# A change to a kernel

A Trainium2 kernel in raw Bass. Each change is traced through the code before it is run; then its result is given, and at the end why.

## The inputs

From the reference program:

~~~python
D_MODEL = 1024
BATCH = 1
SEQ = 1024
DEPTH = 1
GRID_W = 64
HEAD_DIM = 64
D_MIX = D_MODEL
A_HEADS = 8
A_KV_HEADS = 2
B_HEADS = 8
A_WIDTH = A_HEADS * HEAD_DIM
A_KV_WIDTH = A_KV_HEADS * HEAD_DIM
B_WIDTH = B_HEADS * HEAD_DIM
SPLITS = (A_WIDTH, A_KV_WIDTH, A_KV_WIDTH, A_WIDTH, B_WIDTH, B_WIDTH, B_WIDTH, B_WIDTH)
D_IN = sum(SPLITS)
Q_BLOCK = 128
AXIS_DIM = HEAD_DIM // 2
ROPE_PAIRS = AXIS_DIM // 2
ROPE_THETA = 10000.0
NA_KH = 8
NA_KW = 16
NA_COL_BLOCK = 16
NA_BAND = NA_COL_BLOCK + NA_KW
EPS = 1e-6
D_DN = 512
DN_HEADS = 4
DN_HEAD_DIM = 128
CONV_WIDTH = 4
CHUNK = 64
D_ATT = 512
ATT_HEADS = 8
ATT_HEAD_DIM = 64
DILATED_PATTERNS = ((128, 1), (512, 4), (2048, 16))
N_BUCKETS = 32
MAX_DISTANCE = 2048
D_MIX_2 = D_DN + D_ATT
D_IN_2 = 4 * D_DN + 2 * DN_HEADS + 4 * D_ATT
_drawn_inputs = setup_inputs
def setup_inputs(seed=0):
    out = dict(first_inputs(seed))
    for name, value in second_inputs(seed + 1).items():
        if name != "x":
            out[name + "_2"] = value
    return out
def setup_inputs(seed=0):
    import zlib
    import numpy as np
    out = dict(_drawn_inputs(seed))
    spreads = {}
    factors = {'norm_gain': 8.0,
     'q_norm_a': 8.0,
     'k_norm_a': 8.0,
     'na_rpb': 8.0,
     'q_norm_w_2': 8.0,
     'k_norm_w_2': 8.0,
     'rel_bias_2': 3.013}
    for name, (base, spread) in spreads.items():
        noise = np.random.default_rng([zlib.crc32(name.encode()), seed]).standard_normal(out[name].shape)
        drawn = base * np.exp(spread * noise) if base else spread * noise
        out[name] = __import__('jax').numpy.asarray(drawn.astype(out[name].dtype))
    for name, factor in factors.items():
        out[name] = (out[name] * factor).astype(out[name].dtype)
    return out
~~~

## The kernel

This version passes the check below. Parts that the changes do not touch are left out, as marked.

~~~python
from contextlib import ExitStack
import numpy as np
import concourse.bass as bass
from concourse import mybir
F32 = mybir.dt.float32
F32R = mybir.dt.float32r
ACT = mybir.ActivationFunctionType
ALU = mybir.AluOpType
AX = mybir.AxisListType
P = 128
SEQ = 1024
NT = SEQ // P
D = 1024
KT = D // P
HD = 64
# ... lines 16 to 21 left out
GRID_W, ROWS = 64, 16
# ... lines 23 to 30 left out
ATT_HEADS = 8
# ... lines 32 to 37 left out
        self.nc, self.ctx, self.owned, self.side = nc, ctx, [], side
# ... lines 39 to 44 left out
    def sb(self, name, shape, dt=F32):
        return self.ctx.enter_context(self.nc.sbuf_tensor(name, shape, dt, side=self.side))
    def psum(self, name, shape=(P, 8, 512)):
        return self.ctx.enter_context(self.nc.psum_tensor(name, list(shape), F32))
    def sem(self, name):
        self.owned.append(self.nc.alloc_semaphore(name))
        return self.owned[-1]
    def sems(self, name, n):
        return [self.sem(f"{name}{i}") for i in range(n)]
def rows(ap, t, c0=0, c1=None):
# ... lines 55 to 59 left out
class Turner:
    def __init__(self, nc, k, tag, h, ident, hT_hi, hT_lo, ps, banks, h_ready):
        self.nc, self.ident, self.ps, self.banks = nc, ident, ps, banks
# ... lines 63 to 83 left out
    def split_lo(self, dve, t):
        for half in range(2):
            dve.wait_ge(self.hi_ready, 2 * t + half + 1)
            self.nc.vector.tensor_tensor(self.part(t, half, self.hT_lo),
                                         self.ps[:, self.banks[half], :].rearrange("p (k c) -> p k c", k=4),
                                         self.part(t, half, self.hT_hi).bitcast(F32),
                                         ALU.subtract).then_inc(self.lo_ready, 1)
class Norm(Turner):
    def __init__(self, nc, k, tag, x_dram, gain_dram, ident, hT_hi, hT_lo, ps, x_ring, h_ring, gain):
        super().__init__(nc, k, tag, lambda t: h_ring[t % 2], ident, hT_hi, hT_lo, ps, (6, 7), k.sem(tag + "h_ready"))
# ... lines 94 to 137 left out
        self.col0, self.width, self.by, self.chan, self.dst = col0, width, by, chan, dst
        self.spill, self.at, self.silu, self.scale = spill, at, silu, scale
        self.before = before
# ... lines 141 to 143 left out
class Projection:
    RING = 3
    LAG = 3
    def __init__(self, nc, k, tag, w_dram, chunks, hT_hi, hT_lo, ps, norm, more=0, banks=(0, 1, 2, 3, 4, 5)):
        self.norm, self.banks = norm, banks
        self.nc, self.w_dram, self.chunks, self.hi, self.lo, self.ps = nc, w_dram, chunks, hT_hi, hT_lo, ps
# ... lines 150 to 178 left out
    def load_half(self, sp, h):
        ch, kt = self.chunks[0], KT // 2
        src = self.w_dram[h * kt * P:(h + 1) * kt * P, ch.col0:ch.col0 + ch.total].rearrange("(k p) n -> p k n", p=P)
        sp.dma_start(self.raw[:, h * kt:(h + 1) * kt, 0:ch.total], src).then_inc(self.w_loaded if h else self.half_loaded, 16)
    def load_quarter(self, sp, q):
        ch, kt = self.chunks[0], KT // 4
        src = self.w_dram[q * kt * P:(q + 1) * kt * P, ch.col0:ch.col0 + ch.total].rearrange("(k p) n -> p k n", p=P)
        sp.dma_start(self.raw[:, q * kt:(q + 1) * kt, 0:ch.total], src).then_inc(self.w_loaded if q == 3 else self.quarters_loaded, 16)
    def load(self, sp, c):
# ... lines 188 to 190 left out
        src = self.w_dram[:, ch.col0:ch.col0 + ch.total].rearrange("(k p) n -> p k n", p=P)
        sp.dma_start(self.raw[:, :, 0:ch.total], src).then_inc(self.w_loaded, 16)
# ... lines 193 to 198 left out
    def sync(self, sp, also=None):
# ... lines 200 to 209 left out
    def split_hi(self, act, c):
# ... lines 211 to 216 left out
        self.nc.scalar.copy(self.w_hi[:, c % 2, :, 0:w], self.raw[:, :, 0:w]).then_inc(self.w_hi_ready, 1)
    def split_half_hi(self, act, h):
        kt = slice(h * KT // 2, (h + 1) * KT // 2)
        act.wait_ge(self.w_loaded if h else self.half_loaded, 16)
        self.nc.scalar.copy(self.w_hi[:, 0, kt, :], self.raw[:, kt, :]).then_inc(self.w_hi_ready, 1)
    def split_half_lo(self, dve, h):
        kt = slice(h * KT // 2, (h + 1) * KT // 2)
        dve.wait_ge(self.w_hi_ready, h + 1)
        self.nc.vector.tensor_tensor(self.w_lo[:, 0, kt, :], self.raw[:, kt, :], self.w_hi[:, 0, kt, :].bitcast(F32),
                                     ALU.subtract).then_inc(self.w_lo_ready, 1)
    def split_lo(self, eng, ops, c):
        w = self.chunks[c].total
        eng.wait_ge(self.w_hi_ready, c + self.halves)
        ops.tensor_tensor(self.w_lo[:, c % 2, :, 0:w], self.raw[:, :, 0:w],
                                     self.w_hi[:, c % 2, :, 0:w].bitcast(F32), ALU.subtract).then_inc(self.w_lo_ready, 1)
# ... lines 232 to 234 left out
    def multiply(self, pe, c, j, between=None):
# ... lines 236 to 243 left out
        for kt in range(KT):
# ... lines 245 to 247 left out
            if ch.chan:
                tile, half = j // 2, j % 2
                cols, toks = slice(tile * P, (tile + 1) * P), slice(half * 512, half * 512 + 512)
# ... lines 251 to 266 left out
    def empty(self, eng, by, c, j):
        ch, n = self.chunks[c], self.number[c, j]
        eng.wait_ge(self.job_done, n + 1)
        src = self.ps[:, self.bank(n), 0:512 if ch.chan else ch.width]
        if ch.spill is not None:
# ... lines 272 to 274 left out
            dst = self.stage[:, m % self.RING, 0:ch.width]
        else:
            if ch.before is not None:
                ch.before(eng, j)
            dst = ch.dst(j)
# ... lines 280 to 337 left out
class QueryTurns:
    def __init__(self, nc, g, k, ps, bank):
        self.nc, self.g, self.ps, self.bank = nc, g, ps, bank
        self.units = [(t, h) for t in range(NT) for h in range(A_HEADS)]
        self.hi = k.sb("a_q_hi", [P, 2, 4 * P], F32R)
        self.lo = k.sb("a_q_lo", [P, 2, 4 * P], F32R)
        self.twice = k.sb("a_q_twice", [P, 2, 4, 2, HD])
        self.doubled = k.sem("a_q_doubled")
# ... lines 346 to 348 left out
        self.scores_ready = k.sem("a_scores_ready")
    def double(self, pool, grp):
        t, h = self.units[4 * grp]
        if grp >= 2:
            pool.wait_ge(self.transposed, grp - 1)
        src = self.g.qkv_a[:, t, h * HD:(h + 4) * HD].rearrange("p (h d) -> p h d", d=HD)
        self.nc.gpsimd.tensor_copy(self.twice[:, grp % 2, :, :, :],
                                   src.unsqueeze(2).to_broadcast([P, 4, 2, HD])).then_inc(self.doubled, 1)
    def turn(self, pe, grp):
        pe.wait_ge(self.doubled, grp + 1)
# ... lines 359 to 364 left out
    def high(self, act, grp):
        act.wait_ge(self.transposed, grp + 1)
        if grp >= 2:
            act.wait_ge(self.scores_ready, 4 * (grp - 1))
        self.nc.scalar.copy(self.hi[:, grp % 2, :], self.ps[:, self.bank, :]).then_inc(self.hi_ready, 1)
    def low(self, dve, grp):
        dve.wait_ge(self.hi_ready, grp + 1)
        self.nc.vector.tensor_tensor(self.lo[:, grp % 2, :], self.ps[:, self.bank, :], self.hi[:, grp % 2, :].bitcast(F32),
                                     ALU.subtract).then_inc(self.lo_ready, 1)
def project_1_part(nc, g, k, ps, hT_hi, hT_lo, q_turns):
# ... lines 375 to 408 left out
    def sync(sp):
        norm.load(sp, 0)
        norm.load_gain(sp)
        sp.dma_start(g.ident[:, :], g.ident_d).then_inc(g.ident_loaded, 16)
# ... lines 413 to 425 left out
        W = 4 * RIDX * NA_LINE
# ... lines 427 to 431 left out
    def gpsimd(pool):
        pr.gpsimd(pool, 2, KEYS_AT + 1)
        pool.wait_ge(roped, NT)
        for n in range(2 * A_KV):
# ... lines 436 to 438 left out
            src = qkv[:, 4 * half:4 * half + 4, 512 + kv * HD:512 + (kv + 1) * HD]
            nc.gpsimd.tensor_copy(k_twice[:, n % 2, :, :, :],
                                  src.unsqueeze(2).to_broadcast([P, 4, 2, HD])).then_inc(k_doubled, 1)
# ... lines 442 to 472 left out
    def vector(dve):
# ... lines 474 to 520 left out
        for n in range(2 * A_KV):
            kv, half = n // 2, n % 2
            dve.wait_ge(k_transposed, n + 1)
            both = g.kk[:, kv, half * 512:half * 512 + 512]
            step(nc.vector.tensor_copy(both, ps[:, 6 + n % 2, :]))
            lo = g.kk[HD:P, kv, half * 512:half * 512 + 512]
            nc.vector.tensor_tensor(lo, ps[HD:P, 6 + n % 2, :], lo.bitcast(F32), ALU.subtract).then_inc(kk_ready, 1)
# ... lines 528 to 531 left out
    part = Part(sync, gpsimd, tensor, scalar, vector, {"k_transposed": k_transposed, "kk_ready": kk_ready})
    part.projection = pr
    return part
def attention_a_part(nc, g, k, ps, q_turns, before, pt_aside, front):
# ... lines 536 to 539 left out
    q_hi, q_lo = q_turns.hi, q_turns.lo
    v = k.sb("a_v", [P, A_KV, NT, 2, HD], F32R)
    def prob(u):
        return g.tok[:, 4 * (u % 2):4 * (u % 2) + 4, 768:1024]
    pt_hi, pt_lo = ([k.sb(f"a_pt_{n}0", [P, NT, 4 * P], F32R)] + aside for n, aside in (("hi", pt_aside[0::2]), ("lo", pt_aside[1::2])))
# ... lines 545 to 549 left out
    q_lo_ready, scores_ready = q_turns.lo_ready, q_turns.scores_ready
# ... lines 551 to 580 left out
    def split_v(pool, kv):
        v0 = 640 + kv * HD
        src = g.qkv_a[:, :, v0:v0 + HD]
        nc.gpsimd.tensor_copy(v[:, kv, :, 0, :], src).then_inc(v_hi_ready, 1)
        pool.wait_ge(v_hi_ready, kv + 1)
        nc.gpsimd.tensor_tensor(v[:, kv, :, 1, :], src, v[:, kv, :, 0, :].bitcast(F32),
                                ALU.subtract).then_inc(v_lo_ready, 1)
# ... lines 588 to 601 left out
    def tensor(pe):
        def scores(u):
# ... lines 604 to 615 left out
            last.then_inc(scores_ready, 1)
# ... lines 617 to 668 left out
    def vector(dve):
        def row_max(u):
            dve.wait_ge(scores_ready, u + 1)
            s = ps[:, 2 * (u % 2):2 * (u % 2) + 2, :].rearrange("p b n -> p (b n)")
            nc.vector.tensor_reduce(stat[:, 0, u:u + 1], s, AX.X, ALU.max, negate=True).then_inc(max_ready, 1)
        def probs_low(u, half):
            grp, i = u // 4, u % 4
            dve.wait_ge(pt_hi_ready, 2 * u + half + 1)
            nc.vector.tensor_tensor(part(pt_lo, grp, half, i), ps[:, 4 + half, :].rearrange("p (c q) -> p c q", c=4),
                                    part(pt_hi, grp, half, i).bitcast(F32), ALU.subtract).then_inc(pt_lo_ready, 1)
# ... lines 679 to 683 left out
        def add_halves(grp):
# ... lines 685 to 689 left out
            both = ps[:, out_bank(grp), :].rearrange("p (h x d) -> p h d x", x=2, d=HD)
            nc.vector.tensor_reduce(halves_sum[:, grp % 2, :, :], both, AX.X, ALU.add).then_inc(halves_added, 1)
# ... lines 692 to 744 left out
def stage_first(nc, g, near):
    with ExitStack() as ctx:
        k = Kit(nc, ctx)
        ps = k.psum("f_ps")
# ... lines 749 to 763 left out
        def _(sp):
# ... lines 765 to 767 left out
        def _(pool):
# ... lines 769 to 771 left out
        def _(pe):
# ... lines 773 to 775 left out
        def _(act):
# ... lines 777 to 779 left out
        def _(dve):
# ... lines 781 to 783 left out
class NearFront:
    SLOTS = 4
    W = NA_KH * GRID_W
# ... lines 787 to 791 left out
        self.prob = k.sb("b_prob", [P, 2, self.W + 2 * GRID_W])
        self.prob_t = k.sb("b_prob_t", [P, 2, 5 * P])
        self.v = k.sb("b_v", [P, NT, 512])
        self.v_loaded = g.b_v_loaded
    def signals(self, k):
        self.zeroed = k.sem("b_zeroed")
        self.placed = k.sem("b_first_placed")
        self.high_ready = k.sem("b_first_high_ready")
        self.low_ready = k.sem("b_first_low_ready")
    def place(self, pool, u, placed, count):
        p, r = u // ROWS, u % ROWS
        for i in range(2):
            half = slice(i * HD, (i + 1) * HD)
            q = self.g.qbT[half, p, r * GRID_W:(r + 1) * GRID_W]
            hi = self.q_diag[half, u % self.SLOTS, 0, half]
            self.nc.gpsimd.tensor_copy(hi, q).then_inc(placed, 1)
            pool.wait_ge(placed, count + 2 * i + 1)
            self.nc.gpsimd.tensor_tensor(self.q_diag[half, u % self.SLOTS, 1, half], q, hi.bitcast(F32),
                                         ALU.subtract).then_inc(placed, 1)
# ... lines 811 to 824 left out
    def scalar(self, act):
        self.keys_high(0).then_inc(self.high_ready, 1)
    def vector(self, dve):
        dve.wait_ge(self.high_ready, 1)
        self.keys_low(0).then_inc(self.low_ready, 1)
def neighbourhood_part(nc, g, k, ps, w_hi, w_lo, front):
# ... lines 831 to 834 left out
    W = NA_KH * GRID_W
    v, v_loaded = front.v, front.v_loaded
    q_diag, k_hi, k_lo, prob, prob_t = front.q_diag, front.k_hi, front.k_lo, front.prob, front.prob_t
# ... lines 838 to 842 left out
    scores_ready = k.sem("b_scores_ready")
# ... lines 844 to 858 left out
    def send(sp, p, r0, r1):
        sp.wait_ge(out_stored, 2 * (ROWS * p + r1))
        for i in range(2):
            h = 2 * p + i
            dst = g.out_b[:, h * HD:(h + 1) * HD].rearrange("(r c) d -> c r d", c=GRID_W)[:, r0:r1, :]
            sp.dma_start(dst, out[i * HD:(i + 1) * HD, p % 2, r0:r1, :]).then_inc(pair_sent[p % 2], 16)
# ... lines 865 to 873 left out
    def gpsimd(pool):
        for u in range(front.SLOTS, n_units):
            pool.wait_ge(scores_ready, u - front.SLOTS + 1)
            front.place(pool, u, q_placed, 4 * (u - front.SLOTS))
    def tensor(pe, op):
        def scores(u):
# ... lines 880 to 887 left out
            hi, lo = (t[:, p % 2, r0 * GRID_W:r0 * GRID_W + W] for t in (k_hi, k_lo))
            nc.tensor.matmul(ps[:, u % 2, :], q_diag[:, u % 4, 0, :], hi, start=True, stop=False)
            nc.tensor.matmul(ps[:, u % 2, :], q_diag[:, u % 4, 0, :], lo, start=False, stop=False)
            nc.tensor.matmul(ps[:, u % 2, :], q_diag[:, u % 4, 1, :], hi, start=False, stop=True).then_inc(scores_ready, 1)
        def turn_probs(u):
            _, _, tiles, c0 = window(units[u][1])
# ... lines 894 to 905 left out
        def values(u):
            p, r = units[u]
            _, t0, tiles, _ = window(r)
# ... lines 909 to 932 left out
    def vector(dve):
        def bias_and_max(u):
            p, r = units[u]
            first = window(r)[0] - r + NA_KH - 1
            dve.wait_ge(scores_ready, u + 1)
# ... lines 938 to 977 left out
    def scalar(act):
# ... lines 979 to 983 left out
        def empty_first(u):
# ... lines 985 to 987 left out
            nc.scalar.copy(prob_t[:, u % 2, 0:2 * P], ps[:, 2 * (u % 2) + 2, 0:2 * P]).then_inc(pt_first_ready, 1)
        def empty_second(u):
            n = window(units[u][1])[2] - 2
            act.wait_ge(turned_second, u + 1)
            nc.scalar.copy(prob_t[:, u % 2, 2 * P:(2 + n) * P], ps[:, 2 * (u % 2) + 3, 0:n * P]).then_inc(pt_second_by[1], 1)
        def keys_high(p):
            if p >= 2:
                act.wait_ge(scores_ready, ROWS * (p - 1))
# ... lines 996 to 1010 left out
class WeightSplit:
    def __init__(self, nc, k, tag, w_dram, w_hi, w_lo, raw=None, other=None):
        self.nc, self.w_dram, self.hi, self.lo = nc, w_dram, w_hi, w_lo
# ... lines 1014 to 1022 left out
    def split_hi(self, eng, copy, kt):
        eng.wait_ge(self.loaded[kt % 2], 8 * self.counted + 16 * (kt // 2 + 1))
        copy(self.hi[:, kt, :], self.raw[:, kt % 2, :]).then_inc(self.hi_ready, 1)
    def split_lo(self, eng, ops, kt):
        eng.wait_ge(self.hi_ready, self.counted + kt + 1)
        ops.tensor_tensor(self.lo[:, kt, :], self.raw[:, kt % 2, :], self.hi[:, kt, :].bitcast(F32),
                                     ALU.subtract).then_inc(self.lo_ready, 1)
class OutProjection:
    def __init__(self, nc, k, tag, g, ps, w_hi, w_lo, mixed, mixed_ready, hi, lo, other=None):
        self.nc, self.g, self.ps, self.w_hi, self.w_lo = nc, g, ps, w_hi, w_lo
        self.mixed, self.mixed_ready = mixed, mixed_ready
        self.swaps = False
        self.hi, self.lo = hi, lo
# ... lines 1036 to 1041 left out
    def turn(self, pe, t):
        for half in range(2):
# ... lines 1044 to 1047 left out
            for j in range(4):
                c = 4 * half + j
                last = self.nc.tensor.transpose(self.ps[:, n % 4, j * P:(j + 1) * P],
                                                self.mixed[:, t % 2, c * P:(c + 1) * P], self.g.ident[:, :])
            last.then_inc(self.half_turned, 1)
    def multiply(self, pe, t):
        pe.wait_ge(self.lo_ready, self.counted + 2 * t + 2)
        for half in range(2):
# ... lines 1056 to 1058 left out
            cols = slice(half * 512, half * 512 + 512)
            for kt in range(KT):
                hi, lo = self.hi[:, t % 2, kt, :], self.lo[:, t % 2, kt, :]
                for i, (a, b) in enumerate(((hi, self.w_hi), (hi, self.w_lo), (lo, self.w_hi))):
                    last = self.nc.tensor.matmul(self.ps[:, 4 + n % 4, :], a, b[:, kt, cols],
# ... lines 1064 to 1076 left out
    def split_hi(self, act, t):
        for half in range(2):
# ... lines 1079 to 1082 left out
            self.nc.scalar.copy(self.part(self.hi, n), self.turned(n)).then_inc(self.hi_ready, 1)
    def split_lo(self, dve, t):
        for half in range(2):
            n = 2 * t + half
            dve.wait_ge(self.hi_ready, self.counted + n + 1)
            self.nc.vector.tensor_tensor(self.part(self.lo, n), self.turned(n), self.part(self.hi, n).bitcast(F32),
                                         ALU.subtract).then_inc(self.lo_ready, 1)
    def add_half(self, dve, t, half, y, x):
        n = 2 * t + half
        cols = slice(half * 512, half * 512 + 512)
        dve.wait_ge(self.job_done, self.counted + n + 1)
        self.nc.vector.tensor_tensor(y[:, cols], self.ps[:, 4 + n % 4, :], x[:, cols],
# ... lines 1095 to 1098 left out
class BiasLine:
    LINE = SEQ + P
    def __init__(self, k, nc, line_dram, onehot_d, rel_d, ps, banks, onehot_at, line_at):
        self.nc, self.line_dram, self.onehot_d, self.rel_d, self.ps = nc, line_dram, onehot_d, rel_d, ps
        self.banks = banks
        self.onehot = self.piece(onehot_at, 33)
        self.line = self.piece(line_at, ATT_HEADS)
        self.rel = k.sb("bl_rel", [33, ATT_HEADS])
# ... lines 1107 to 1118 left out
    def tensor(self, pe):
        pe.wait_ge(self.loaded, 32)
        for p in range(3):
            if p >= 2:
                pe.wait_ge(self.third_copied, p - 1)
            self.nc.tensor.matmul(self.ps[0:ATT_HEADS, self.banks[p % 2], 0:self.LINE // 3], self.rel[:, :],
                                  self.onehot[:, p, :], start=True, stop=True).then_inc(self.third_ready, 1)
    def vector(self, dve):
        for p in range(3):
            dve.wait_ge(self.third_ready, p + 1)
            self.nc.vector.tensor_copy(self.line[:, p, :],
                                       self.ps[0:ATT_HEADS, self.banks[p % 2], 0:self.LINE // 3]).then_inc(self.third_copied, 1)
class Gates:
# ... lines 1132 to 1148 left out
        self.upper, self.ps, self.bank = upper, ps, bank
# ... lines 1150 to 1184 left out
    def vector(self, dve):
# ... lines 1186 to 1198 left out
        step(nc.vector.tensor_tensor(sc[:, 2], a_in, sc[:, 7, 0, :].unsqueeze(1).to_broadcast([P, NT, DN_HEADS]), ALU.add))
# ... lines 1200 to 1206 left out
        step(nc.vector.tensor_tensor(sc[:, 2], sc[:, 2], sc[:, 6, 0, :].unsqueeze(1).to_broadcast([P, NT, DN_HEADS]), ALU.mult))
# ... lines 1208 to 1216 left out
def project_part(nc, g, k, ps, w_hi, w_lo, gates, near, send):
    att_tok = g.tok
# ... lines 1219 to 1240 left out
    conv_in = k.sb("conv_in", [P, 2, SEQ + 3])
    conv_y = k.sb("conv_y", [P, 2, SEQ])
# ... lines 1243 to 1260 left out
    att = [Chunk(AQ2 + c * CW, CW, "act", dst=lambda t, c=c: att_tok[:, t, c * CW:(c + 1) * CW]) for c in range(4)]
# ... lines 1262 to 1265 left out
    def conv_chunk(i):
# ... lines 1267 to 1272 left out
        def dst(j):
# ... lines 1274 to 1276 left out
        return Chunk(col, CW, "act", chan=True, dst=dst, before=before)
# ... lines 1278 to 1280 left out
    turner = Turner(nc, k, "n2_", lambda t: att_tok[:, t, :], g.ident, w_hi, w_lo, ps, TURN, h_ready)
# ... lines 1282 to 1344 left out
    def gpsimd(pool):
        def mix(t):
            pool.wait_ge(gate_loaded[t % 2], 16 * (t // 2 + 1))
            nc.gpsimd.tensor_tensor(gate[:, t % 2, 0:512], att_tok[:, t, 0:512], gate[:, t % 2, 0:512],
# ... lines 1349 to 1402 left out
    def scalar(act):
# ... lines 1404 to 1413 left out
        def silu(n):
# ... lines 1415 to 1418 left out
            dst = g.vT[:, n, :] if n < 4 else g.kT[:, slots[n] - 4, :] if slots[n] >= 4 else g.qT[:, slots[n], :]
            nc.scalar.activation(dst, conv_y[:, n % 2, :], ACT.Silu).then_inc(silu_done, 1)
            if n >= 4:
                act.wait_ge(silu_done, n + 1)
                nc.scalar.activation(conv_y[:, n % 2, :], dst, ACT.Square).then_inc(squared, 1)
# ... lines 1424 to 1469 left out
    def vector(dve):
# ... lines 1471 to 1480 left out
        def scale(t, i):
# ... lines 1482 to 1487 left out
            dst, by, ready = (yt, final_gain, y_ready) if i == 0 else (att_tok[:, t, :], gain2, h_ready)
            nc.vector.scalar_tensor_tensor(dst, yt, stat[:, i, 3, t:t + 1], by, ALU.mult, ALU.mult).then_inc(ready, 1)
# ... lines 1490 to 1497 left out
        last = NT - 1
# ... lines 1499 to 1513 left out
        for t in range(NT):
            dve.wait_ge(pr.emptied["act"], 3 * NT + t + 1)
            x = att_tok[:, t, :]
# ... lines 1517 to 1522 left out
        q_rstd = head_stat[:, 1, :].rearrange("p (t h) -> p t h", h=16)[:, :, 0:ATT_HEADS]
        step(nc.vector.tensor_scalar(q_rstd, q_rstd, HD ** -0.5, None, ALU.mult))
        dve.wait_ge(consts_loaded, 32)
        for t in range(NT):
            x = att_tok[:, t, :].rearrange("p (h d) -> p h d", d=HD)
            step(nc.vector.tensor_tensor(x, x, head_stat[:, 1, t * 16:(t + 1) * 16].unsqueeze(2).to_broadcast([P, 16, HD]),
                                         ALU.mult))
            x4 = att_tok[:, t, :].rearrange("p (w h d) -> p w h d", w=2, d=HD)
            nc.vector.tensor_tensor(x4, x4, gain[:, :, :].unsqueeze(2).to_broadcast([P, 2, 8, HD]),
# ... lines 1532 to 1534 left out
        for n in range(12):
# ... lines 1536 to 1544 left out
            step(nc.vector.tensor_scalar(acc, conv_in[:, n % 2, 3:3 + SEQ], conv_w[:, s, 3:4], None, ALU.mult))
            for i in (2, 1, 0):
                taps = nc.vector.scalar_tensor_tensor(acc, conv_in[:, n % 2, i:i + SEQ], conv_w[:, s, i:i + 1], acc,
# ... lines 1548 to 1563 left out
def delta_part(nc, g, k, ps, gates, projection):
# ... lines 1565 to 1578 left out
    S = k.sb("d_S", [P, H4, P])
# ... lines 1580 to 1687 left out
    def tensor(pe, following):
        class front:
            @staticmethod
            def keys(t):
# ... lines 1692 to 1696 left out
                for h in range(H4):
                    last = nc.tensor.transpose(bank(1)[:, h, :], g.kT[:, h, t * P:(t + 1) * P], g.ident[:, :])
                last.then_inc(s["kt_ready"], 1)
            @staticmethod
            def values(t):
                if t >= 3:
                    pe.wait_ge(s["S_ready"], 2 * (t - 2))
                for h in range(H4):
                    last = nc.tensor.transpose(bank(2)[:, h, :], g.vT[:, h, t * P:(t + 1) * P], g.ident[:, :])
# ... lines 1706 to 1719 left out
            def khat_turn(t):
                pe.wait_ge(s["khat_ready"], t + 1)
                for h in range(H4):
                    last = nc.tensor.transpose(bank(1)[:, h, :], khat[:, h, :], g.ident[:, :])
# ... lines 1724 to 1836 left out
    def vector(dve, following):
        class front:
            @staticmethod
            def ends(t):
# ... lines 1841 to 1843 left out
                nc.vector.tensor_tensor(tl[:, :], gch[:, t % 2, :, CHUNK - 1], gc[:, t, :], ALU.subtract).then_inc(s["ends_ready"], 1)
            @staticmethod
            def keys(t):
# ... lines 1847 to 1852 left out
                nc.vector.tensor_tensor(khat[:, :, :], bank(1), rk.unsqueeze(2).to_broadcast([P, H4, P]),
                                        ALU.mult).then_inc(s["khat_ready"], 1)
            @staticmethod
            def values(t):
# ... lines 1857 to 1859 left out
                nc.vector.tensor_tensor(vb[:, t % 2, :, :], bank(2), beta[:, t, :].unsqueeze(2).to_broadcast([P, H4, P]),
# ... lines 1861 to 1881 left out
            def attn(t):
                dve.wait_ge(s["level_masked"], LEVELS * t + 1)
                nc.vector.tensor_tensor(T[:, t % 2, :, :], levels[:, LEVELS + 1, :].unsqueeze(1).to_broadcast([P, H4, CHUNK]),
                                        Al[:, t % 2, 0, :, :], ALU.subtract).then_inc(s["T0_ready"], 1)
# ... lines 1886 to 1894 left out
        class inv:
# ... lines 1896 to 1899 left out
            def update(t, l):
                m = (LEVELS - 1) * t + l - 1
                dve.wait_ge(s["dX_ready"], m + 1)
                nc.vector.tensor_tensor(X[:, t % 2, :, :], X[:, t % 2, :, :], own(4), ALU.subtract).then_inc(s["X_ready"], 1)
# ... lines 1904 to 1912 left out
        class rec:
            @staticmethod
            def read(t, c):
# ... lines 1916 to 1921 left out
                nc.vector.tensor_tensor(vnew[r, :, :], u[r, t % 2, :, :], bank(6 + c)[r, :, :], ALU.subtract).then_inc(s["vnew_ready"], 1)
# ... lines 1923 to 1950 left out
    def scalar(act, following):
        class front:
# ... lines 1953 to 1976 left out
            def khat_turn(t):
# ... lines 1978 to 1980 left out
                nc.scalar.copy(khatT[:, :, :], bank(1)).then_inc(s["khatT_ready"], 1)
# ... lines 1982 to 2003 left out
        class inv:
            @staticmethod
            def z(t, l):
# ... lines 2007 to 2010 left out
                nc.scalar.copy(Z[:, :, :], own(3)).then_inc(s["Z_copied"], 1)
# ... lines 2012 to 2020 left out
            def apply_u(t):
# ... lines 2022 to 2024 left out
                nc.scalar.copy(u[:, t % 2, :, :], bank(1)).then_inc(s["u_copied"], 1)
            @staticmethod
            def apply_w(t):
# ... lines 2028 to 2031 left out
                nc.scalar.copy(w_cols, ps[:, 5:8:2, 0:H4 * CHUNK].rearrange("p c (h j) -> p h c j", h=H4)).then_inc(s["w_copied"], 1)
        class rec:
            @staticmethod
            def read(t, c):
# ... lines 2036 to 2040 left out
                nc.scalar.copy(oq[other, :, :], bank(6 + c)[other, :, :]).then_inc(s["oq_ready"], 1)
# ... lines 2042 to 2053 left out
    def gpsimd(pool, following):
        def over_heads(m):
            return m.unsqueeze(1).to_broadcast([P, H4, CHUNK])
        def per_row(col, width=P):
            return col.unsqueeze(2).to_broadcast([P, H4, width])
# ... lines 2059 to 2158 left out
    part = Part(sync, gpsimd, tensor, scalar, vector, s)
    part.sync_rest = sync_rest
    return part
ORDER = (7, 0, 6, 1, 5, 2, 4, 3)
def causal_part(nc, g, k, ps, w_hi, w_lo, delta):
    units = [(h, i) for h in range(ATT_HEADS) for i in ORDER]
# ... lines 2165 to 2177 stand in the diff
    low_ready = k.sem("c_low_ready")
    scores_ready = k.sem("c_scores_ready")
    max_ready = k.sem("c_max_ready")
    prob_ready = k.sem("c_prob_ready")
    pt_by = {"act": k.sem("c_pt_by_act"), "dve": k.sem("c_pt_by_dve")}
    out_ready = k.sem("c_out_ready")
    recip_ready = k.sem("c_recip_ready")
    out_stored = k.sem("c_out_stored")
    def blocks(u):
        return units[u][1] + 1
# ... lines 2188 to 2201 stand in the diff
        return sum(emptier(*job) == by for job in turns[:turn_number[u, piece] + 1])
    def wait_emptied(eng, u, piece):
        by = emptier(u, piece)
# ... lines 2205 to 2275 stand in the diff
            for piece, (first, end) in enumerate(pieces(u)):
                n = turn_number[u, piece]
                if n >= 2:
                    wait_emptied(pe, *turns[n - 2])
                for j in range(first, end):
                    last = nc.tensor.transpose(ps[:, 4 + n % 2, (j - first) * P:(j - first + 1) * P],
                                               prob[:, u % 3, j * P:(j + 1) * P], g.ident[:, :])
                last.then_inc(turned, 1)
        def values(u):
# ... lines 2285 to 2291 left out
            for j in range(blocks(u)):
                for q in range(2):
                    last = nc.tensor.matmul(ps[q * HD:(q + 1) * HD, 6 + u % 2, 0:HD],
                                            prob_t[:, u % 3, j * P + q * HD:j * P + (q + 1) * HD],
                                            v[:, j, h * HD:(h + 1) * HD], start=(j == 0), stop=(j == blocks(u) - 1))
            last.then_inc(out_ready, 1)
        for _ in range(4):
            yield
# ... lines 2300 to 2303 left out
        for part in range(4):
            turn_prep(0, part)
            yield
        scores(0)
        scores(1)
        for u in range(n_units):
            if u + 2 < n_units:
                scores(u + 2)
# ... lines 2312 to 2319 stand in the diff
        values(n_units - 2)
        pe.wait_ge(max_ready, n_units)
        out.turn(pe, 0)
# ... lines 2323 to 2337 stand in the diff
            dve.wait_ge(scores_ready, u + 1)
            if u % NT == 0:
                dve.wait_ge(table_loaded[h % 2], 16 * (h // 2 + 1))
            if u >= 3:
                dve.wait_ge(turned, turns_through(u - 3))
            s = ps[:, score_bank(u):score_bank(u) + 2, :].rearrange("p b n -> p (b n)")[:, 0:width]
            nc.vector.tensor_tensor_reduce(prob[:, u % 3, 0:width], s, table[:, h % 2, width - 1::-1],
                                           -1.0, -NEG, ALU.add, ALU.min, stat[:, 0, u:u + 1]).then_inc(max_ready, 1)
        def empty(u):
            for piece, (first, end) in enumerate(pieces(u)):
                n = turn_number[u, piece]
                if emptier(u, piece) == "dve":
# ... lines 2350 to 2352 left out
                    nc.vector.tensor_copy(prob_t[:, u % 3, first * P:end * P],
                                          ps[:, 4 + n % 2, 0:(end - first) * P]).then_inc(pt_by["dve"], 1)
        def store(u):
# ... lines 2356 to 2360 left out
            nc.vector.tensor_scalar(g.att_tok[:, i, h * HD:(h + 1) * HD], ps[:, 6 + u % 2, 0:HD], stat[:, 2, u:u + 1],
                                    None, ALU.mult).then_inc(out_stored, 1)
        for _ in range(4):
            yield
        for part in range(4):
            low(0, part)
            yield
# ... lines 2368 to 2370 left out
        yield
        out.factors(dve)
        for u in range(n_units):
# ... lines 2374 to 2376 left out
                out.mix(dve, 0)
            if u == n_units - 1:
                out.mix(dve, 1)
            if u >= 3:
                store(u - 3)
# ... lines 2382 to 2399 stand in the diff
            nc.scalar.activation(s, s, ACT.Exp, bias=stat[:, 0, u:u + 1], scale=-1.0,
                                 accum_out=stat[:, 1, u:u + 1]).then_inc(prob_ready, 1)
        def empty(u):
            for piece, (first, end) in enumerate(pieces(u)):
                n = turn_number[u, piece]
                if emptier(u, piece) == "act":
# ... lines 2406 to 2408 left out
                    nc.scalar.copy(prob_t[:, u % 3, first * P:end * P],
                                   ps[:, 4 + n % 2, 0:(end - first) * P]).then_inc(pt_by["act"], 1)
        for _ in range(4):
            yield
        for part in range(4):
            high(0, part)
            yield
        exponentials(0)
        exponentials(1)
        for u in range(n_units):
# ... lines 2419 to 2426 stand in the diff
    return Part(sync, gpsimd, tensor, scalar, vector, {"max_ready": max_ready, "out_ready": out_ready, "weights_low": ws.lo_ready,
                                                          "out_stored": out_stored})
class First:
    def __init__(self, op, gate_loaded, b_loaded, x_loaded, weights):
        self.op, self.gate_loaded, self.b_loaded, self.x_loaded, self.weights = op, gate_loaded, b_loaded, x_loaded, weights
class Out2:
    pass
def out_2_part(nc, g, k, ps, w_hi, w_lo, causal, first):
    N = ATT_HEADS * NT
    gate = g.c_raw[:, 0, :].rearrange("p (n c) -> p n c", n=2)
    z = g.c_raw[:, 1, :].rearrange("p (n c) -> p n c", n=2)
    x, y, mixed = g.c_prob_t, g.c_prob, g.c_table
    mT_hi, mT_lo = (t[:, :, :].rearrange("p a (k c) -> p a k c", k=KT) for t in (g.c_q_hi, g.c_q_lo))
# ... lines 2440 to 2489 left out
    def gpsimd(pool):
# ... lines 2491 to 2498 left out
        for t in range(NT):
# ... lines 2500 to 2502 left out
            src = g.vT[:, :, t * P:(t + 1) * P]
            if t >= 2:
                pool.wait_ge(op.half_turned, op.counted + 2 * (t - 1))
            step(nc.gpsimd.tensor_tensor(m, src, fac[:, 3, t, :].unsqueeze(2).to_broadcast([P, DN_HEADS, DK]), ALU.mult))
            step(nc.gpsimd.tensor_tensor(m, m, norm_w[:, :].unsqueeze(1).to_broadcast([P, DN_HEADS, DK]), ALU.mult))
# ... lines 2508 to 2541 left out
    def mix(dve, t):
        if t >= 2:
            dve.wait_ge(op.half_turned, op.counted + 2 * (t - 1))
        dve.wait_ge(causal.s["out_stored"], N - NT + ORDER.index(t) + 1)
        dve.wait_ge(gate_loaded[t % 2], LOADED + 16 * (t // 2 + 1))
        nc.vector.tensor_tensor(mixed[:, t % 2, 512:D], g.att_tok[:, t, 0:512], gate[:, t % 2, :],
# ... lines 2548 to 2563 left out
def stage_second(nc, g, w_hi, w_lo, out_weights, near_ctx, front):
    with ExitStack() as ctx:
        k = Kit(nc, ctx)
        ps = k.psum("s_ps")
# ... lines 2568 to 2572 left out
        values = Kit(nc, ctx, clears=False, side="right")
        g.vT = values.sb("vT", [P, 4, SEQ])
        heads_ctx = ctx.enter_context(ExitStack())
        heads = Kit(nc, heads_ctx, clears=False, side="right")
        with ExitStack() as turned:
            t = Kit(nc, turned, clears=False, side="right")
            g.mT_hi = t.sb("o1_mT_hi", [P, 2, KT, P], F32R)
            g.mT_lo = t.sb("o1_mT_lo", [P, 2, KT, P], F32R)
        g.kT = heads.sb("kT", [P, 4, SEQ])
        g.qT = heads.sb("qT", [P, 4, SEQ])
        with ExitStack() as early_ctx:
            early = Kit(nc, early_ctx, clears=False)
            gates = g.gates
            project, projection = project_part(nc, g, early, ps, w_hi, w_lo, gates, near, send)
            k.owned += early.owned
        out_weights.close()
        heads_ctx.close()
        with ExitStack() as delta_ctx:
# ... lines 2591 to 2596 stand in the diff
        w_hi = k.sb("w_out2_hi", [P, KT, D], F32R)
        w_lo = k.sb("w_out2_lo", [P, KT, D], F32R)
        g.c_prob = k.sb("c_prob", [P, 3, SEQ])
        g.c_prob_t = k.sb("c_prob_t", [P, 3, SEQ])
        g.c_stat = k.sb("c_stat", [P, 3, ATT_HEADS * NT])
        g.o2_norm_w = k.sb("o2_norm_w", [P, DK])
        g.o2_fac = k.sb("o2_fac", [P, 4, NT, DN_HEADS])
        k.sb("c_margin", [P, 512])
        g.osq = k.sb("d_osq", [P, DN_HEADS, P])
# ... lines 2606 to 2612 stand in the diff
        out = out_2_part(nc, g, k, ps, w_hi, w_lo, causal, projection.first)
        block = ctx.enter_context(nc.Block())
        @block.sync
        def _(sp):
            near.sync(sp)
            project.sync(sp, delta)
# ... lines 2619 to 2622 left out
        def _(pool):
# ... lines 2624 to 2627 left out
            for _ in rest:
# ... lines 2629 to 2631 left out
        def _(pe):
# ... lines 2633 to 2636 left out
            for _ in rest:
# ... lines 2638 to 2640 left out
        def _(act):
# ... lines 2642 to 2645 left out
            for _ in rest:
# ... lines 2647 to 2649 left out
        def _(dve):
# ... lines 2651 to 2654 left out
            for _ in rest:
# ... lines 2656 to 2672 left out
    same = i // CHUNK == j // CHUNK
# ... lines 2674 to 2679 left out
def second_inputs(f, everywhere):
    rel = np.ones((33, ATT_HEADS), np.float32)
# ... lines 2682 to 2688 left out
def second_arrays(nc, g):
# ... lines 2690 to 2696 left out
    g.v_att, g.gate2, g.z = (scratch("s_" + n, (SEQ, 512)) for n in ("v_att", "gate2", "z"))
    g.line = scratch("s_line", (ATT_HEADS, BiasLine.LINE))
# ... lines 2699 to 2701 left out
def build(nc, g):
    def scratch(name, shape):
        return nc.dram_tensor(name, list(shape), F32, kind=g.scratch_kind).ap()
    g.gate1 = scratch("s_gate1", (SEQ, D))
    g.vb = scratch("s_vb", (SEQ, 512))
    g.out_b = scratch("s_out_b", (SEQ, 512))
    g.x1 = scratch("s_x1", (SEQ, D))
    with ExitStack() as top:
        whole = Kit(nc, top, clears=False)
        g.ident = whole.sb("ident", [P, P])
# ... lines 2712 to 2718 left out
        g.att_tok = g.tok
# ... lines 2720 to 2723 left out
        first = Kit(nc, near_ctx, clears=False, side="right")
        g.na_table = first.sb("na_table", [P, 4 * RIDX, GRID_W])
        g.qbT = first.sb("qbT", [P, 4, SEQ])
        g.kbT = first.sb("kbT", [P, 4, SEQ])
        g.kk = first.sb("kk", [P, A_KV, SEQ], F32R)
# ... lines 2729 to 2731 left out
        both = Kit(nc, out_weights, clears=False)
        w_hi = both.sb("w_out_hi", [P, KT, D], F32R)
        w_lo = both.sb("w_out_lo", [P, KT, D], F32R)
        stage_second(nc, g, w_hi, w_lo, out_weights, near_ctx, front)
def shape_constants():
    t = np.arange(SEQ)
# ... lines 2738 to 2759 left out
    at = GRID_W - NA_KW
# ... lines 2761 to 2767 left out
def kernel(**inputs):
# ... lines 2769 to 2774 left out
    g.out = nc.dram_tensor("out", [SEQ, D], F32, kind="ExternalOutput").ap()
    build(nc, g)
    r = run_bass_kernel_spmd(nc, [arrays], core_ids=[0])
    return r.results[0]["out"].reshape(1, SEQ, D)
# ... lines 2779 to 2790 left out
~~~

## The check

Each version is built for the chip and then run in the instruction-level simulator with its race detector on. The run must end, and the outputs must be finite and agree with the reference within bounds. A version can fail by a data race, a semaphore race, a deadlock, NaN or inf, wrong values, a read of memory that it has not written, or a refusal by the build. The simulator fills memory that was never written with NaN and refuses most reads of bytes that still belong to an earlier tile. The race detector takes semaphore waits and drains, with what follows from them, as order. Queue order serves between TensorE's matmuls and transposes, except in the row-tile case below; on another engine it does not order a compute instruction's write after an earlier compute instruction's read, whatever the distance. It also counts as data races, when nothing orders them, two engines on one PSUM bank and 32-partition quadrant, reads included; two matmuls from different row tiles of one tiling mode into one bank and quadrant; and two Pool instructions in which different Q7 cores both read or both write the same 16 partitions, the cores being counted from each operand's start partition. A wait on an engine's compute instruction covers its earlier compute instructions. Most reads of SBUF or PSUM bytes last written under another tensor's name are refused, padding included.

## Change 1, to the kernel above

~~~diff
--- before.py
+++ after.py
@@ -2165,13 +2165,14 @@
     n_units = len(units)
     PREP_AT = (0, 1, 3, 4)
     PREP_BANK = 3
-    v, table, kk, q_hi, q_lo = g.c_v, g.c_table, g.c_kk, g.c_q_hi, g.c_q_lo
-    prob, prob_t, twice = g.c_prob, g.c_prob_t, g.c_twice
+    v, table = g.c_v, g.c_table
+    kk, q_hi, q_lo = ([both[:, 0, :], both[:, 1, :], g.c_third[:, n, :]] for n, both in enumerate((g.c_kk, g.c_q_hi, g.c_q_lo)))
+    prob, prob_t = g.c_prob, g.c_prob_t
     ws = WeightSplit(nc, k, "c_w_", g.w_out2, w_hi, w_lo, g.c_raw, delta.weights)
     stat = g.c_stat
     table_loaded = k.sems("c_table_loaded", 2)
     v_loaded = k.sem("c_v_loaded")
-    doubled = k.sem("c_doubled")
+    q_doubled = k.sem("c_q_doubled")
     prep_turned = k.sem("c_prep_turned")
     turned = k.sem("c_turned")
     high_ready = k.sem("c_high_ready")
@@ -2188,14 +2189,14 @@
     def pieces(u):
         return [(j, min(j + 4, blocks(u))) for j in range(0, blocks(u), 4)]
     def preps(u):
-        h = u // NT + 1
-        return [(h, PREP_AT.index(u % NT))] if u % NT in PREP_AT and h < ATT_HEADS else []
+        h = u // NT
+        return [((h + 1) // 2, PREP_AT.index(u % NT))] if u % NT in PREP_AT and h % 2 and h + 1 < ATT_HEADS else []
     turns = [(u, piece) for u in range(n_units) for piece in range(len(pieces(u)))]
     turn_number = {job: n for n, job in enumerate(turns)}
     def score_bank(u):
         return 2 * (u % 2)
-    def prep_bank(h, part):
-        return part + 1 if h == 0 else PREP_BANK
+    def prep_bank(pair, part):
+        return part + 1 if pair == 0 else PREP_BANK
     def emptier(u, piece):
         return "dve" if piece == 1 or u % 4 == 3 else "act"
     def pieces_emptied(u, piece, by):
@@ -2205,71 +2206,63 @@
         eng.wait_ge(pt_by[by], pieces_emptied(u, piece, by))
     def turns_through(u):
         return turn_number[u, len(pieces(u)) - 1] + 1
-    def half_of(t, h, part):
-        return t[:, h % 2, (part % 2) * 512:(part % 2) * 512 + 512]
+    def half_of(t, h, part, side):
+        return t[h % 3][side * HD:(side + 1) * HD, (part % 2) * 512:(part % 2) * 512 + 512]
     def sync(sp):
         def load_table(h):
             if h >= 2:
                 sp.wait_ge(max_ready, NT * (h - 1))
             band = bass.AP(tensor=g.line.tensor, offset=h * BiasLine.LINE, ap=[[1, P], [1, SEQ]])
             sp.dma_start(table[:, h % 2, :], band).then_inc(table_loaded[h % 2], 16)
+        def double(pair, part):
+            sp.wait_ge(low_ready, 8 * pair + 2 * part + 2)
+            for side in range(2):
+                h = 2 * pair + side
+                for m in (q_hi, q_lo):
+                    sp.dma_start(half_of(m, h, part, 1 - side).bitcast(F32), half_of(m, h, part, side).bitcast(F32)).then_inc(q_doubled, 16)
         load_table(0)
         sp.wait_ge(delta.s["kt_ready"], NT)
         sp.dma_start(v[:, :, :], g.v_att.rearrange("(t p) c -> p t c", p=P)).then_inc(v_loaded, 16)
+        double(0, 0)
+        double(0, 1)
         sp.wait_ge(delta.s["o_summed"], NT)
         load_table(1)
         ws.load(sp, 0)
         ws.load(sp, 1)
         for h in range(2, ATT_HEADS):
+            load_table(h)
+            if h % 2 == 0:
+                double(h // 2, 0)
+                double(h // 2, 1)
             ws.load(sp, h)
-            load_table(h)
     def gpsimd(pool):
-        def double(h, part):
-            m = 4 * h + part
-            if m >= 2:
-                pool.wait_ge(prep_turned, m - 1)
-            c0 = (512 if part < 2 else 0) + h * HD
-            src = g.att_tok[:, 4 * (part % 2):4 * (part % 2) + 4, c0:c0 + HD]
-            nc.gpsimd.tensor_copy(twice[:, m % 2, :, :, :],
-                                  src.unsqueeze(2).to_broadcast([P, 4, 2, HD])).then_inc(doubled, 1)
-        double(0, 0)
-        yield
-        double(0, 1)
-        yield
-        for _ in range(3):
+        for _ in range(8):
             yield
-        double(0, 2)
-        yield
-        double(0, 3)
-        yield
-        yield
         pool.wait_ge(delta.s["o_ready"], NT)
         for h in range(ATT_HEADS):
-            if h + 1 < ATT_HEADS:
-                for part in range(4):
-                    double(h + 1, part)
             ws.split_hi(pool, nc.gpsimd.tensor_copy, h)
             ws.split_lo(pool, nc.gpsimd, h)
     def tensor(pe, out):
-        def turn_prep(h, part):
-            pe.wait_ge(doubled, 4 * h + part + 1)
-            if h >= 1:
-                pe.wait_ge(low_ready, 4 * h + part)
+        def turn_prep(pair, part):
+            if pair >= 1:
+                pe.wait_ge(low_ready, 8 * pair + 2 * part)
+            c0 = (0 if part < 2 else 512) + pair * P
             for j in range(4):
-                src = twice[:, part % 2, j, :, :].rearrange("p a d -> p (a d)")
-                last = nc.tensor.transpose(ps[:, prep_bank(h, part), j * P:(j + 1) * P], src, g.ident[:, :])
+                last = nc.tensor.transpose(ps[:, prep_bank(pair, part), j * P:(j + 1) * P],
+                                           g.att_tok[:, 4 * (part % 2) + j, c0:c0 + P], g.ident[:, :])
             last.then_inc(prep_turned, 1)
         def scores(u):
             h, i = units[u]
-            pe.wait_ge(low_ready, 4 * h + 4)
+            pe.wait_ge(low_ready, 8 * (h // 2) + 8)
+            pe.wait_ge(q_doubled, 128 * (h // 2) + 128)
             if u >= 2:
                 pe.wait_ge(max_ready, u - 1)
             q = slice(i * P, (i + 1) * P)
             for half in range((blocks(u) + 3) // 4):
                 cols = slice(512 * half, min(512 * half + 512, P * blocks(u)))
                 bank = ps[:, score_bank(u) + half, 0:cols.stop - cols.start]
-                nc.tensor.matmul(bank, q_hi[:, h % 2, q], kk[:, h % 2, cols], start=True, stop=False)
-                last = nc.tensor.matmul(bank, q_lo[:, h % 2, q], kk[:, h % 2, cols], start=False, stop=True)
+                nc.tensor.matmul(bank, q_hi[h % 3][:, q], kk[h % 3][:, cols], start=True, stop=False)
+                last = nc.tensor.matmul(bank, q_lo[h % 3][:, q], kk[h % 3][:, cols], start=False, stop=True)
             last.then_inc(scores_ready, 1)
         def turn_probs(u):
             pe.wait_ge(prob_ready, u + 1)
@@ -2312,8 +2305,8 @@
             if u == 0:
                 pe.wait_ge(delta.s["o_ready"], NT)
             turn_probs(u)
-            for h, part in preps(u):
-                turn_prep(h, part)
+            for pair, part in preps(u):
+                turn_prep(pair, part)
             if u >= 2 and u % 2 == 0:
                 values(u - 2)
                 values(u - 1)
@@ -2323,15 +2316,17 @@
         values(n_units - 1)
         yield
     def vector(dve, out):
-        def low(h, part):
-            bank = prep_bank(h, part)
-            dve.wait_ge(high_ready, 4 * h + part + 1)
-            if part < 2:
-                dst = half_of(kk, h, part)[HD:P, :]
-                nc.vector.tensor_tensor(dst, ps[HD:P, bank, :], dst.bitcast(F32), ALU.subtract).then_inc(low_ready, 1)
-            else:
-                nc.vector.tensor_tensor(half_of(q_lo, h, part), ps[:, bank, :], half_of(q_hi, h, part).bitcast(F32),
-                                        ALU.subtract).then_inc(low_ready, 1)
+        def low(pair, part):
+            bank = prep_bank(pair, part)
+            for side in range(2):
+                dve.wait_ge(high_ready, 8 * pair + 2 * part + side + 1)
+                turned_side = ps[side * HD:(side + 1) * HD, bank, :]
+                h = 2 * pair + side
+                if part < 2:
+                    hi, dst = half_of(q_hi, h, part, side), half_of(q_lo, h, part, side)
+                else:
+                    hi, dst = half_of(kk, h, part, side), half_of(kk, h, part, 1 - side)
+                nc.vector.tensor_tensor(dst, turned_side, hi.bitcast(F32), ALU.subtract).then_inc(low_ready, 1)
         def bias_and_max(u):
             h, i = units[u]
             width = P * blocks(u)
@@ -2382,18 +2377,19 @@
             if u + 2 < n_units:
                 bias_and_max(u + 2)
             empty(u)
-            for h, part in preps(u):
-                low(h, part)
+            for pair, part in preps(u):
+                low(pair, part)
         for u in range(n_units - 3, n_units):
             store(u)
         yield
     def scalar(act, out):
-        def high(h, part):
-            act.wait_ge(prep_turned, 4 * h + part + 1)
-            if h >= 2:
-                act.wait_ge(scores_ready, NT * (h - 1))
-            dst = half_of(kk if part < 2 else q_hi, h, part)
-            nc.scalar.copy(dst, ps[:, prep_bank(h, part), :]).then_inc(high_ready, 1)
+        def high(pair, part):
+            act.wait_ge(prep_turned, 4 * pair + part + 1)
+            if pair >= 1:
+                act.wait_ge(scores_ready, NT * (2 * pair - 1))
+            for side in range(2):
+                dst = half_of(q_hi if part < 2 else kk, 2 * pair + side, part, side)
+                nc.scalar.copy(dst, ps[side * HD:(side + 1) * HD, prep_bank(pair, part), :]).then_inc(high_ready, 1)
         def exponentials(u):
             act.wait_ge(max_ready, u + 1)
             s = prob[:, u % 3, 0:P * blocks(u)]
@@ -2419,8 +2415,8 @@
             if u == 4:
                 out.root(act)
             empty(u)
-            for h, part in preps(u):
-                high(h, part)
+            for pair, part in preps(u):
+                high(pair, part)
             if u + 2 < n_units:
                 exponentials(u + 2)
         yield
@@ -2591,6 +2587,7 @@
             early = Kit(nc, delta_ctx, clears=False)
             shared = Kit(nc, ctx, clears=False, side="right")
             g.c_v = shared.sb("c_v", [P, NT, 512])
+            g.c_third = shared.sb("c_third", [P, 3, SEQ], F32R)
             delta = delta_part(nc, g, early, ps, gates, projection)
             delta.weights = near.weights
             k.owned += early.owned
@@ -2606,7 +2603,7 @@
         g.c_kk = k.sb("c_kk", [P, 2, SEQ], F32R)
         g.c_q_hi = k.sb("c_q_hi", [P, 2, SEQ], F32R)
         g.c_q_lo = k.sb("c_q_lo", [P, 2, SEQ], F32R)
-        g.c_twice = k.sb("c_twice", [P, 2, 4, 2, HD])
+        k.sb("c_room", [P, SEQ])
         g.c_table = k.sb("c_table", [P, 2, SEQ])
         g.c_raw = k.sb("c_raw", [P, 2, SEQ])
         causal = causal_part(nc, g, k, ps, w_hi, w_lo, delta)
~~~

### Trace

1. The diff, hunk by hunk.
- Names: `kk`, `q_hi`, `q_lo` become lists of three slots, the third in `g.c_third[:, n, :]`; `twice` goes; semaphore `doubled` becomes `q_doubled`.
- `preps`, `prep_bank`: preparation runs per pair of heads, during odd heads; banks 1–4 for pair 0, bank 3 afterwards.
- `half_of`, `sync`: slot `h % 3`, 64-partition sides; `double` issues four SBUF-to-SBUF DMAs per part; `load_table(h)` now precedes `ws.load(sp, h)`.
- `gpsimd`: copies and their `prep_turned` waits are removed; eight yields remain.
- `turn_prep`, `scores`: transposes read 128 columns of `g.att_tok` directly; new waits on `low_ready` and `q_doubled`.
- TensorE, VectorE and ScalarE loops: `h` renamed to `pair`.
- `low`, `high`: two instructions per part, one per side.
- `stage_second`: `c_third` `[P, 3, SEQ]` F32R on the right side; `c_twice` replaced by `c_room` of the same 4096 bytes.

2. Values. For pair 0, part 2, `c0 = 512`: head 0's keys land on partitions 0–63, head 1's on 64–127. `high` writes each to its own side of `kk[h % 3]`; `low` writes the remainder to `1 - side`. Queries get hi and lo on their own side, and `double` copies both across. The two matmuls contract 128 rows and give (q_hi + q_lo)·(k_hi + k_lo). The product matches the old one.

3. PSUM banks. `low` side 0 waits `high_ready >= 8*pair + 2*part + 1` and reads `ps[0:64, bank]` while ScalarE may read `ps[64:128, bank]`. Do they collide? The Trainium skill, "PSUM — Partial Sum Buffer", states that different quadrants of one bank run clean; these are quadrants 0–1 against 2–3. Reuse of bank 3: `turn_prep(1, 0)` waits `low_ready >= 8`, `turn_prep(1, 1)` waits 10, `turn_prep(3, 3)` waits 30, each the full count of earlier `low` instructions, which themselves follow the matching `high`. No overlap remains.

4. Slot reuse. Pair 1 (heads 2, 3; slots 2, 0) is prepared at u = 8, 9, 11, 12 behind `scores_ready >= 8`: head 0 is finished. Pair 2 (slots 1, 2) waits 24, covering heads 1 and 2. Pair 3 (slots 0, 1) waits 40, covering heads 3 and 4. `low` follows `high`, and `double` follows `low_ready >= 8*pair + 2*part + 2`, so every writer inherits that order.

5. `q_doubled`. Eight DMAs per pair give 128; `scores` waits 128, 256, 384, 512. Can a later pair's increments fill the count? `double(1, 0)` needs `low_ready >= 10`, hence `turn_prep(1, 0)`, which TensorE issues only after it passed the wait for 128 in `scores(0)`. The same chain holds for pairs 2 and 3. Each count is first met by its own eight DMAs in full.

6. Progress. `scores(16)` is issued at u = 14 and needs `low_ready >= 16` (last preparation at u = 12) and `q_doubled >= 256`. SyncE gets there through `load_table(2)` (`max_ready >= 8`) and `double(1, 1)` (`low_ready >= 12`), neither of which needs `scores(16)`. For h = 6: `max_ready >= 40`, `low_ready >= 28`, needed at u = 46. The waits inside `ws.load` are left out. The printed lines form no cycle.

7. Removed waits. The Pool waits on `prep_turned` guarded only `twice`, which is gone. The moved read of `g.att_tok` is on TensorE; the lines ahead of `turn_prep(0, 0)` are left out. `store` writes column block h only after that head's scores, which follow the transposes of its pair.

8. Operands. The DMAs view both sides as F32 through `.bitcast(F32)`, so no cast is asked of the SyncE queue. Whether an F32 DMA write may feed a float32r matmul, the Trainium skill does not say. The key `low` writes partitions 64–127 from inputs on 0–63, with one PSUM and one SBUF input; this stays an open point of lesser weight.

9. First write of `c_third`. On the right side `vT` comes first, then `kT` and `qT`, released by `heads_ctx.close()`. `c_v` takes the place of `kT` (its load waits `kt_ready >= NT`), so `c_third` lies over `qT`. Its first write, `high(1, 0)`, follows `prep_turned >= 5`, after `pe.wait_ge(delta.s["o_ready"], NT)` at u = 0. Timing is covered; space is the next question.

10. Space, in bytes per partition, of tensors alive when `c_raw` is allocated.
- `w_out2_hi`, `w_out2_lo`: 65536.
- `c_prob`, `c_prob_t`: 24576.
- `c_stat` 768, `o2_norm_w` 512 (DK taken as the head width 128), `o2_fac` 512.
- `c_margin`, `d_osq`: 4096.
- `c_kk`, `c_q_hi`, `c_q_lo`: 24576.
- `c_room` 4096, `c_table` 8192, `c_raw` 8192.
- Subtotal 141056.
- `ident` 512 and `g.tok`, eight tiles of 1024 fp32 columns, 32768; its allocation line is left out, its indexing gives the size. Left side: 174336.
- Right side: `vT` 16384, `c_v` 16384, `c_third` 12288, all held in `ctx`: 45056.
- Total 219392. Before the change: 207104.

The Trainium skill, "SBUF — State Buffer", gives 224 KiB active less 16 KiB of descriptor scratch, about 208 KiB = 212992. The passing version leaves at most 5888 bytes; the change adds 12288 and gives nothing back, since `c_room` keeps the bytes of `c_twice`. The excess is at least 6400 bytes, and unprinted tensors only add to it.

11. Does the passing code agree with that limit? The line that constructs the Bass object is left out. With a top at 212992, `qT` spans 163840–180224. The left side ends near 174336, so `c_raw` spans about 166144–174336, table slot 1 162048–166144, table slot 0 157952–162048. Slot 1 and `c_raw` then overlap `qT`; slot 0 does not. The sync code matches this: `load_table(0)` goes out at once, while `load_table(1)` and `ws.load(sp, 0)` stand behind `o_summed >= NT`. `c_third` would take 167936–180224, the range into which `c_raw` must extend. Both are live allocations, so the last left-side tensor has no room.

12. Weighing. Values, banks, slots, semaphores and progress hold on the printed lines. The space overrun of step 10 is independent of any schedule and is met while the kernel is traced, before any instruction runs, most likely at `c_raw` or just before it. The open operand points of step 8 would also surface at build time. The forecast is a refusal by the build for lack of SBUF space.

Verdict before the run: the build refuses it (chance of passing: 12 in 100).

### Result

The version passed the check. It also gave the right result on a Trainium2 chip.

## Why change 1 passed

A near version failed with a data race:

~~~text
RaceCondition: Serialization hazard (Pool instruction with Q7 core 4 writing SBUF partitions 64-79 then Pool instruction with Q7 core 0 writing SBUF partitions 64-79): the earlier instruction is Pool instruction #456 and engine Pool is only synchronized with Pool instructions through #454 when the current instruction issues; two Q7 cores both reading, or both writing, the same 16 SBUF partitions at the same time can corrupt data and hang the Pool engine (seen on trn2 hardware). Make the Pool engine wait for the earlier instruction's completion before it issues the current one.
Earlier instruction:
[cut]
~~~

From that version to this one:

~~~diff
--- before.py
+++ after.py
@@ -2215,7 +2215,15 @@
             band = bass.AP(tensor=g.line.tensor, offset=h * BiasLine.LINE, ap=[[1, P], [1, SEQ]])
             sp.dma_start(table[:, h % 2, :], band).then_inc(table_loaded[h % 2], 16)
+        def double(pair, part):
+            sp.wait_ge(low_ready, 8 * pair + 2 * part + 2)
+            for side in range(2):
+                h = 2 * pair + side
+                for m in (q_hi, q_lo):
+                    sp.dma_start(half_of(m, h, part, 1 - side).bitcast(F32), half_of(m, h, part, side).bitcast(F32)).then_inc(q_doubled, 16)
         load_table(0)
         sp.wait_ge(delta.s["kt_ready"], NT)
         sp.dma_start(v[:, :, :], g.v_att.rearrange("(t p) c -> p t c", p=P)).then_inc(v_loaded, 16)
+        double(0, 0)
+        double(0, 1)
         sp.wait_ge(delta.s["o_summed"], NT)
         load_table(1)
@@ -2223,25 +2231,14 @@
         ws.load(sp, 1)
         for h in range(2, ATT_HEADS):
+            load_table(h)
+            if h % 2 == 0:
+                double(h // 2, 0)
+                double(h // 2, 1)
             ws.load(sp, h)
-            load_table(h)
     def gpsimd(pool):
-        def double(pair, part):
-            pool.wait_ge(low_ready, 8 * pair + 2 * part + 2)
-            for side in range(2):
-                for m in (q_hi, q_lo):
-                    last = nc.gpsimd.tensor_copy(half_of(m, 2 * pair + side, part, 1 - side), half_of(m, 2 * pair + side, part, side))
-            last.then_inc(q_doubled, 1)
-        for _ in range(5):
+        for _ in range(8):
             yield
-        double(0, 0)
-        yield
-        double(0, 1)
-        yield
-        yield
         pool.wait_ge(delta.s["o_ready"], NT)
         for h in range(ATT_HEADS):
-            if h % 2 and h + 1 < ATT_HEADS:
-                for part in range(2):
-                    double((h + 1) // 2, part)
             ws.split_hi(pool, nc.gpsimd.tensor_copy, h)
             ws.split_lo(pool, nc.gpsimd, h)
@@ -2258,5 +2255,5 @@
             h, i = units[u]
             pe.wait_ge(low_ready, 8 * (h // 2) + 8)
-            pe.wait_ge(q_doubled, 2 * (h // 2) + 2)
+            pe.wait_ge(q_doubled, 128 * (h // 2) + 128)
             if u >= 2:
                 pe.wait_ge(max_ready, u - 1)
~~~

The most exposed place is `double`, which writes 64-partition halves across sides. The near version did this with `nc.gpsimd.tensor_copy`, behind only `pool.wait_ge(low_ready, ...)`, which did not cover Pool instruction #456 of the message.

The deciding rule comes from the message: two Q7 cores may not write the same 16 partitions unordered. With cores counted from the operand's start partition, the side-0 copy, whose destination starts at partition 64, has core 0 on partitions 64-79. Instruction #456 has core 4 there, so it is likely a 128-partition Pool write; the message cuts its name. On trn2 this has been seen to corrupt data and hang the engine, as the message says; the near version was not run on a chip.

This version issues the copies as `sp.dma_start(half_of(m, h, part, 1 - side).bitcast(F32), ...)`, so no Q7 core takes part. `sp.wait_ge(low_ready, 8 * pair + 2 * part + 2)` orders them after the writers. `pe.wait_ge(q_doubled, 128 * (h // 2) + 128)` demands all 8 × 16 increments. The next pair's DMAs cannot fill that count, since they need `turn_prep` of that pair, which TensorE issues after passing the wait.

The build accepted `c_third`, and the chip run gave the right result.

The trace in hindsight. Step 10 adds correctly to 219392 but assumed the limit: "about 208 KiB = 212992". The Trainium skill, "SBUF — State Buffer", gives that figure with the SWDGE scratch reserved; active size is 229376, which leaves 9984 bytes. Every printed `dma_start` is on `sp`, so a smaller or absent scratch is likely. The verdict rested on an unprinted constructor and an inferred `g.tok`, yet step 12 stated the overrun as a fact. The claim of step 10 that "The excess is at least 6400 bytes" is false, since the build found room for every tensor.

Step 11 took the `o_summed` wait as confirmation: "The sync code matches this". The addresses in step 11 are unproven, and its conclusion that "the last left-side tensor has no room" is false, since the build placed that tensor.

Steps 2 to 6 recount correctly and close the ordering risks they name on the printed lines; they supported a pass.

To carry over. When an added SBUF tensor puts a total between 208 KiB and 224 KiB per partition, establish whether the descriptor scratch is reserved before forecasting a refusal. When a Pool copy writes from a start partition other than 0, check that it waits on the preceding Pool instructions.
